# A change to a kernel

A Trainium2 kernel in raw Bass. Each change is traced through the code before it is run; then its result is given, and at the end why.

## The inputs

From the reference program:

~~~python
D_MODEL = 1024
BATCH = 1
SEQ = 256
DEPTH = 1
DEC_BATCH = 1
DEC_SEQ = 1024
PAST_LEN = 128
N_META = 16
D_MIX = D_MODEL
HG_WIDTH = D_MIX // 2
HG_HEADS = 4
HG_HEAD_DIM = HG_WIDTH // HG_HEADS
CONV_WIDTH = D_MIX - HG_WIDTH
CONV_KERNEL = 31
CONV_PAD = (CONV_KERNEL - 1) // 2
CHUNK = 32
META_PAD = (-N_META) % CHUNK
D_FF = 2816
FFN_RES = 0.5
Z_WIDTH = 5 * HG_WIDTH + 2 * CONV_WIDTH
RMS_EPS = 1e-6
LN_EPS = 1e-5
kernel_name = 'hymba_hgrn2_conformer_encoder'
_drawn_inputs = setup_inputs
def setup_inputs(seed: int = 0) -> dict:
    key = jax.random.key(seed)
    ks = jax.random.split(key, 24)
    f32 = jnp.float32
    def nrm(k, shape, scale):
        return jax.random.normal(k, shape, f32) * scale
    def gain(k, shape):
        return 1.0 + 0.02 * jax.random.normal(k, shape, f32)
    return {
        'x_prompt': nrm(ks[0], (BATCH, SEQ, D_MODEL), 1.0),
        'x_sample': nrm(ks[1], (DEC_BATCH, DEC_SEQ, D_MODEL), 1.0),
        'meta_tokens': nrm(ks[2], (N_META, D_MODEL), 1.0),
        'ffn1_norm': gain(ks[3], (DEPTH, D_MODEL)),
        'ffn1_w_gate': nrm(ks[4], (DEPTH, D_MODEL, D_FF), D_MODEL ** -0.5),
        'ffn1_w_up': nrm(ks[5], (DEPTH, D_MODEL, D_FF), D_MODEL ** -0.5),
        'ffn1_w_down': nrm(ks[6], (DEPTH, D_FF, D_MODEL), D_FF ** -0.5),
        'mix_norm': gain(ks[7], (DEPTH, D_MODEL)),
        'w_in': nrm(ks[8], (DEPTH, D_MODEL, Z_WIDTH), D_MODEL ** -0.5),
        'lb_logits': nrm(ks[9], (DEPTH + 1, 2, HG_WIDTH), 0.5),
        'hg_norm': gain(ks[10], (DEPTH, HG_WIDTH)),
        'conv_w': nrm(ks[11], (DEPTH, CONV_KERNEL, CONV_WIDTH), CONV_KERNEL ** -0.5),
        'conv_b': nrm(ks[12], (DEPTH, CONV_WIDTH), 0.02),
        'conv_ln_g': gain(ks[13], (DEPTH, CONV_WIDTH)),
        'conv_ln_b': nrm(ks[14], (DEPTH, CONV_WIDTH), 0.02),
        'w_out': nrm(ks[15], (DEPTH, D_MIX, D_MODEL), D_MIX ** -0.5),
        'ffn2_norm': gain(ks[16], (DEPTH, D_MODEL)),
        'ffn2_w_gate': nrm(ks[17], (DEPTH, D_MODEL, D_FF), D_MODEL ** -0.5),
        'ffn2_w_up': nrm(ks[18], (DEPTH, D_MODEL, D_FF), D_MODEL ** -0.5),
        'ffn2_w_down': nrm(ks[19], (DEPTH, D_FF, D_MODEL), D_FF ** -0.5),
        'final_norm': gain(ks[20], (D_MODEL,)),
    }
def setup_inputs(seed=0):
    import zlib
    import numpy as np
    out = dict(_drawn_inputs(seed))
    spreads = {}
    factors = {'ffn1_norm': 6.535,
     'mix_norm': 4.339,
     'lb_logits': 3.378,
     'hg_norm': 23.09,
     'conv_b': 33.768,
     'conv_ln_g': 200.0,
     'conv_ln_b': 200.0,
     'ffn2_norm': 22.413,
     'final_norm': 25.639}
    for name, (base, spread) in spreads.items():
        noise = np.random.default_rng([zlib.crc32(name.encode()), seed]).standard_normal(out[name].shape)
        drawn = base * np.exp(spread * noise) if base else spread * noise
        out[name] = __import__('jax').numpy.asarray(drawn.astype(out[name].dtype))
    for name, factor in factors.items():
        out[name] = (out[name] * factor).astype(out[name].dtype)
    return out
~~~

## The kernel

This version passes the check below. Parts that the changes do not touch are left out, as marked.

~~~python
from contextlib import ExitStack, contextmanager
import numpy as np
import concourse.bass as bass
from concourse import mybir
F32 = mybir.dt.float32
F32R = mybir.dt.float32r
U8 = mybir.dt.uint8
ACT = mybir.ActivationFunctionType
ALU = mybir.AluOpType
P = 128
META = 16
PROMPT = 256
SAMPLE = 1024
T = META + PROMPT + SAMPLE
DATA = PROMPT + SAMPLE
# ... lines 16 to 20 left out
W = 512
HEADS = 4
NCH = DATA // P
PCH = PROMPT // P
LEVELS = (1, 2, 4, 8, 16, 32, 64)
# ... lines 26 to 28 left out
LN_EPS = 1e-5
BUF = T * 4
GLU_LEN = META + PROMPT + PAD + META + SAMPLE + PAD
GLU_B = (GLU_LEN * 4 + 31) // 32 * 32
COUT_LEN = PROMPT + PAD + META + SAMPLE
# ... lines 34 to 37 left out
COL_PIECES = [(0, 512), (512, 1024), (1024, DATA)]
# ... lines 39 to 48 left out
for _name, _n in ([("v", len(V_PIECES)), ("diag", 3)] + [(h, 3) for h in LEVELS]
# ... lines 50 to 55 left out
REC_BASE = (3, 4)
PE_FIRST = [2, 2, 2, 2, 2, 2, 2, 2, 2, 2, 2, 2, 2, 2]
TAPS_BEFORE = {0: 2, 1: 2, 2: 2, 3: 2}
TAPS_NOW = {4: 3, 5: 2, 6: 2, 7: 3, 8: 2, 9: 2, 10: 3, 11: 2, 12: 2, 13: 2}
# ... lines 60 to 66 stand in the diff
    return 0 if c == PCH else c
class Count:
    def __init__(self):
        self.fixed, self.i, self.per = 0, None, 0
    def now(self, more=0):
        return self.fixed + more if self.i is None else self.i * self.per + (self.fixed + more)
    def add(self, n=1):
# ... lines 74 to 87 left out
def encoder(nc, x_prompt, x_sample, meta_tokens, ffn1_norm, ffn1_w_gate, ffn1_w_up, ffn1_w_down, mix_norm,
# ... lines 89 to 91 left out
    with ctx:
# ... lines 93 to 117 left out
        T1, T2 = at("T1", [T], F32, o_t1), at("T2", [T], F32, o_t2)
        XT = at("XT", [NCH, D], F32, o_hid)
        XM = at("XM", [D], F32, o_r)
        STG = at("STG", [P], F32, o_xl)
        CWS = at("CWS", [W], F32, o_xl + 512)
# ... lines 123 to 128 stand in the diff
        YB = at("YB", [HEADS, T], F32, o_xl)
        CR = at("CR", [4, T], F32, o_xl + HEADS * BUF)
        CSQ = at("CSQ", [4, T], F32, o_xh + HEADS * BUF)
        SQ0 = at("SQ0", [NCH, D], F32, o_xh)
# ... lines 133 to 135 left out
        for n, shape, dt, size in (("ident", [P], F32, 4), ("ones", [P], F32, 4), ("masks", [len(LEVELS), P], U8, 1),
                                   ("VM", [P], F32, 4), ("COL", [NVEC], F32, 4), ("CWT", [4, TAPS], F32, 4),
                                   ("LB", [8], F32, 4), ("OLB", [8], F32, 4), ("LBM", [8], F32, 4),
                                   ("FL", [2, NCH], F32, 4), ("RS", [NCH + 1], F32, 4), ("RH", [NCH], F32, 4)):
            small[n] = at(n, shape, dt, take(int(np.prod(shape)) * size))
        ident, ones, masks, VM, COL, CWT, LB, OLB, LBM, FL, RS, RH = (small[n] for n in (
            "ident", "ones", "masks", "VM", "COL", "CWT", "LB", "OLB", "LBM", "FL", "RS", "RH"))
        PS = ctx.enter_context(nc.psum_tensor("PS", [P, 4096], F32))
        SET = [PS[:, 0:1536], PS[:, 1536:3072]]
# ... lines 145 to 148 left out
        def sem(name):
            return ctx.enter_context(nc.semaphore(name))
        raw_loaded = [sem(f"raw_loaded{s}") for s in range(RING)]
        split_hi = [sem(f"split_hi{s}") for s in range(RING)]
        split_lo = [sem(f"split_lo{s}") for s in range(RING)]
        t_full = [sem(f"t_full{s}") for s in range(2)]
        t_free = [sem(f"t_free{s}") for s in range(2)]
        c_full = [sem(f"c_full{s}") for s in range(2)]
        c_free = [sem(f"c_free{s}") for s in range(2)]
        x_loaded = [sem(f"x_loaded{t}") for t in range(NCH + 1)]
        const_loaded, cw_loaded, masks_loaded = sem("const_loaded"), sem("cw_loaded"), sem("masks_loaded")
        ones_set, lb_exp, lb_step, pad_set = (sem(n) for n in (
            "ones_set", "lb_exp", "lb_step", "pad_set"))
        sq_ready, acc_ready, xh_ready, xl_ready, rms_ready, r_ready = (sem(n) for n in (
            "sq_ready", "acc_ready", "xh_ready", "xl_ready", "rms_ready", "r_ready"))
        rows_ready, ms_ready, diag_ready = sem("rows_ready"), sem("ms_ready"), sem("diag_ready")
        hms_ready, hdiag_ready = sem("hms_ready"), sem("hdiag_ready")
        silu_ready, prod_ready, hid_hi, hid_lo = (sem(n) for n in ("silu_ready", "prod_ready", "hid_hi", "hid_lo"))
        h_saved, y_saved, c_saved, c_back, y_back = (sem(n) for n in ("h_saved", "y_saved", "c_saved", "c_back", "y_back"))
        h_back = [sem(f"h_back{n}") for n in range(KD)]
        (glu_sig, glu_ready, conv_ready, q_sig, q_ready, f_sig, kf_raw, kf_ready, f_ready, fb_sig, kb_raw, kb_ready,
         fb_ready, g_sig, bks_ready, osq_ready, orms_ready, ors_ready, yn_ready, y_ready) = (sem(n) for n in (
             "glu_sig", "glu_ready", "conv_ready", "q_sig", "q_ready", "f_sig", "kf_raw", "kf_ready", "f_ready",
             "fb_sig", "kb_raw", "kb_ready", "fb_ready", "g_sig", "bks_ready", "osq_ready", "orms_ready",
             "ors_ready", "yn_ready", "y_ready"))
# ... lines 174 to 182 stand in the diff
        HEAD_SLOTS = [0, 1, 2, 0, 1, 2, 1]
        FFN_UNITS = 6 * GROUPS
        OUT_SLOTS = [n % RING for n in range(KD)]
        RESIDUAL = {n: H[:, n, META:T] for n in (0, 1, 2, 6, 7)}
        RESIDUAL.update({3: R[:, META:T], 4: GLU[:, 0:DATA], 5: COUT[:, 0:DATA]})
        FFN1_S0, FFN2_S0 = 0, KD % RING
        def ffn_counts(uses, tiles=None):
            return [(u, 4) for u in uses] + [(t, 12) for t in tiles or []]
        def head_counts(uses, tiles=None):
# ... lines 192 to 194 left out
        def _(sp):
            for t in range(NCH):
                src = x_prompt[0, t * P:(t + 1) * P, :] if t < PCH else x_sample[0, (t - PCH) * P:(t - PCH + 1) * P, :]
                sp.dma_start(XT[:, t, :], src).then_inc(x_loaded[t], 16)
            uses = [Count() for _ in range(RING)]
            def load(s, src, dst):
                sp.wait_ge(split_hi[s], uses[s].now())
                sp.wait_ge(split_lo[s], uses[s].now())
                sp.sem_inc(sp_passed, 1)
                sp.dma_start(dst(WR[:, s, :]), src).then_inc(raw_loaded[s], 16)
# ... lines 205 to 207 left out
            def ffn(w_gate, w_up, w_down, s0):
# ... lines 209 to 215 left out
                def down(j):
                    rows = w_down[0].rearrange("(g c p) n -> g p c n", c=2, p=P)
                    for half in range(2):
                        src = rows[bass.ds(j, 1), :, :, half * 512:(half + 1) * 512].rearrange("g p c n -> (g p) c n")
# ... lines 220 to 242 left out
            for t in range(NCH):
                sp.wait_ge(xo_ready[t % 2], t // 2 + 1)
                dst = y_prompt[0, t * P:(t + 1) * P, :] if t < PCH else y_sample[0, (t - PCH) * P:(t - PCH + 1) * P, :]
                sp.dma_start(dst, XO[:, t, :]).then_inc(out_stored, 16)
            sp.wait_ge(out_stored, 16 * NCH)
        @block.gpsimd
        def _(pool):
            pool.memset(ones[:], 1.0).then_inc(ones_set, 1)
            pool.sem_inc(sc_free, 1)
            pool.dma_start(ident[:], ident_d).then_inc(const_loaded, 16)
            for row, src in ((G_FFN1, ffn1_norm), (G_MIX, mix_norm), (G_FFN2, ffn2_norm),
                             (HGN, hg_norm), (CB, conv_b), (LNG, conv_ln_g), (LNB, conv_ln_b)):
                n = src.shape[1] // P
                pool.dma_start(STG[row:row + n, :], src.rearrange("a (k p) -> (a k) p", p=P)).then_inc(const_loaded, 16)
# ... lines 257 to 264 left out
            def save_c(i):
                pool.wait_ge(conv_ready, i + 1)
                pool.sem_inc(pool_passed, 1)
# ... lines 268 to 271 left out
            def save_y(i):
                pool.wait_ge(y_ready, i + 1)
                pool.sem_inc(pool_passed, 1)
# ... lines 275 to 277 left out
                pool.sem_inc(sc_free, 1)
            with pool.Fori(0, EARLY) as i:
# ... lines 280 to 282 left out
            pool.wait_ge(c_saved, 32 * EARLY)
            for n in range(EARLY):
                pool.dma_start(YB[:, n, META:T], ysave[n]).then_inc(y_back, 16)
            for n in range(EARLY):
                pool.dma_start(CR[:, n, META:T], csave[n]).then_inc(c_back, 16)
            def residual_back(n):
                pool.dma_start(RESIDUAL[n], hsave[n][:, META:T]).then_inc(h_back[n], 16)
# ... lines 290 to 299 stand in the diff
        @block.tensor
        def _(pe):
            uses = [Count() for _ in range(RING)]
            tiles = [Count(), Count()]
            def claim(s):
                pe.wait_ge(t_free[s], tiles[s].now())
                tiles[s].add()
            def unit(s):
                pe.wait_ge(split_lo[s], uses[s].now(1))
# ... lines 309 to 316 left out
            def columns_in(count0):
                for t in range(-1, NCH):
# ... lines 319 to 327 left out
                    mm.then_inc(t_full[s], 1)
            pieces = [Count(), Count()]
            def small_piece(b):
                pe.wait_ge(c_free[b], pieces[b].now(1))
                pieces[b].add()
                return CB_[b]
            def row_sums(n, lo):
                pe.wait_ge(acc_ready, (KD - 1) * n)
                bank = small_piece(0)
                for c in ([] if lo else ["meta"]) + list(range(NCH)):
                    a, b = chunk_cols(c)
                    col = NCH if c == "meta" else c
# ... lines 340 to 372 left out
            def ffn(lo, s0, xnorm, hid0):
# ... lines 374 to 383 left out
                def down(even, chunks, after=None):
                    pe.wait_ge(hid_lo, chunks)
                    for half in range(2):
                        slot = nxt()
                        unit(slot)
                        for q in range(4):
# ... lines 390 to 394 left out
                            mm.then_inc(t_full[s], 1)
# ... lines 396 to 405 left out
            def rec(stage, h, chunks_between):
                base = h * (PIECES // 2)
                def piece(name, n):
                    q = STAGE[name] + n
                    pe.wait_ge(c_free[q % 2], base + (REC_BASE[q % 2] + q // 2 + 1))
                    return CB_[q % 2], c_full[q % 2]
# ... lines 412 to 423 left out
                if stage == 0:
                    pe.wait_ge(bks_ready, h + 1)
                    for n, (c0, c1) in enumerate(CHUNK_PIECES):
                        bank, full = piece("diag", n)
                        for c in range(c0, c1):
                            a, b = chunk_cols(c)
                            mm = nc.tensor.matmul(bank[:, (c - c0) * P:(c - c0 + 1) * P], KS[:, a:b], Q[:, a:b],
                                                  start=True, stop=True)
                        mm.then_inc(full, 1)
                    chunks_between(1)
# ... lines 434 to 447 stand in the diff
                                                      start=True, stop=True)
                        mm.then_inc(full, 1)
                if stage == 7:
                    pe.wait_ge(level_up, 7 * h + 7)
                    for name, pieces, A in (("tf", TF_PIECES, AF), ("tb", TB_PIECES, AB)):
                        for n, cs in enumerate(pieces):
                            if (name, n) in (("tf", 2), ("tb", 1)):
                                chunks_between(1)
                            bank, full = piece(name, n)
# ... lines 457 to 509 left out
            nc.tensor.transpose(SET[0][:, 0:NVEC], STG[0:NVEC, :], ident[0:NVEC, 0:NVEC]).then_inc(t_full[0], 1)
# ... lines 511 to 515 left out
            mm.then_inc(t_full[1], 1)
# ... lines 517 to 519 left out
            def head(i, z, r):
                for pos in range(7):
# ... lines 522 to 528 left out
                    for half in range(2):
# ... lines 530 to 541 left out
                        if z and half == 0:
                            claim(s)
                        if r:
                            chunks_between(PE_FIRST[2 * pos + half])
                            rec(2 * pos + half, i - 1, chunks_between)
                        if z and pos == 6 and half == 1:
                            chunks_between(2)
                            rec("v", i, chunks_between)
                        chunks_between(4)
                    if z:
                        ends[0].then_inc(t_full[s], 1)
                    if first:
                        row_sums(1, 0)
# ... lines 555 to 567 stand in the diff
                    mm = nc.tensor.matmul(SET[0][:, a:b], ones[:], T1[:, META + a:META + b], start=True, stop=True)
                mm.then_inc(t_full[0], 1)
            for slot in range(14):
                out = EARLY_OUT.get(slot)
                left = [0, EARLY if out else 0]
                def chunks_between(n):
                    for k in range(left[0], min(left[0] + n, left[1])):
                        if k == 0:
                            claim(out[1])
                        if slot == min(EARLY_OUT):
                            unit(EARLY_SLOTS[k])
                            pe.wait_ge(xl_ready, 2 * KD + k + 1)
                        mm = product(out[1], (EARLY_SLOTS[k], out[0] * P), lambda a, b: XH[:, k, a:b],
                                     lambda a, b: XL[:, k, a:b], blocks(META), k == 0, k == EARLY - 1)
                        if k == EARLY - 1:
                            mm.then_inc(t_full[out[1]], 1)
# ... lines 584 to 601 stand in the diff
            def out_chunks(n, ks):
                for k in ks:
                    mm = product(n % 2, (OUT_SLOTS[n], (k - EARLY) * P), lambda a, b: XH[:, k, a:b],
                                 lambda a, b: XL[:, k, a:b], blocks(META), k == HEADS, k == EARLY)
                if EARLY in ks:
                    mm.then_inc(t_full[n % 2], 1)
            conv_ks = range(HEADS, KD)
            pe.wait_ge(xl_ready, 3 * KD - 1)
            for n in range(2):
                unit(OUT_SLOTS[n])
                claim(n % 2)
# ... lines 613 to 625 left out
        def _(act):
            uses = [Count() for _ in range(RING)]
            tiles = [Count(), Count()]
            def split(s, settled=True, n=1024):
                act.wait_ge(raw_loaded[s], uses[s].now(1) * 16)
                if settled:
                    for b in range(2):
                        act.wait_ge(t_full[b], tiles[b].now())
                nc.scalar.activation(WH[:, s, 0:n], WR[:, s, 0:n], ACT.Copy).then_inc(split_hi[s], 1)
                uses[s].add()
            def roots(n, lo):
# ... lines 637 to 639 left out
                nc.scalar.activation(RS[:, 0:NCH], RS[:, 0:NCH], ACT.Sqrt).then_inc(rms_ready, 1)
# ... lines 641 to 643 left out
            def squared(n, k, lo):
                if k >= 2:
                    act.wait_ge(acc_ready, (KD - 1) * (n - 1) + k - 1)
                nc.scalar.activation((T1 if k else T2)[:, lo:T], H[:, k, lo:T], ACT.Square).then_inc(sq_ready, 1)
# ... lines 648 to 658 left out
            def ffn(lo, s0, hid0, final_norm_, gain, more):
# ... lines 660 to 684 left out
                for half in range(2):
                    if half == 0 or more:
                        split(nxt())
                    for q in range(4):
                        b, k = q % 2, 4 * half + q
                        tiles[b].add()
                        act.wait_ge(t_free[b], tiles[b].now())
# ... lines 692 to 701 left out
            for t in range(-1, NCH):
# ... lines 703 to 705 left out
                else:
                    ins = nc.scalar.activation(SQ0[:, t, :], XT[:, t, :], ACT.Square, accum_out=RS[:, t:t + 1])
                if t == NCH - 1:
                    ins.then_inc(rows_ready, 1)
                s = (t + 1) % 2
                tiles[s].add()
                if s == 1:
                    act.wait_ge(t_full[s], tiles[s].now())
                    nc.scalar.activation(H[:, :, META + t * P:META + (t + 1) * P],
                                         SET[s][:, 0:D].rearrange("p (k n) -> p k n", k=KD), ACT.Copy).then_inc(t_free[s], 1)
            split(FFN1_S0, settled=False)
            act.wait_ge(t_free[0], tiles[0].now())
            act.wait_ge(t_free[1], tiles[1].now())
# ... lines 719 to 722 left out
            def rec(stage, h):
                base = h * (PIECES // 2)
                def piece(name, n):
                    q = STAGE[name] + n
                    act.wait_ge(c_full[q % 2], base + (REC_BASE[q % 2] + q // 2 + 1))
                    return CB_[q % 2], c_free[q % 2]
# ... lines 729 to 732 left out
                if stage == "v":
                    for n, cs in enumerate(V_PIECES):
                        bank, free = piece("v", n)
                        if cs[0] == "meta":
                            nc.scalar.activation(VM[0:META, :], bank[0:META, 0:P], ACT.Copy)
# ... lines 738 to 743 stand in the diff
                            bank, free = piece(name, n)
                            at0 = n * 4 * P
                            if cs[0] == "meta":
                                nc.scalar.activation(dst[0:META, 0:P], bank[0:META, 0:P], ACT.Copy)
                                cs, at0, bank = cs[1:], at0 + P, bank[:, P:512]
                            nc.scalar.activation(dst[:, at0:at0 + len(cs) * P], bank[:, 0:len(cs) * P],
                                                 ACT.Copy).then_inc(free, 1)
                if stage == 9:
                    for n, (c0, c1) in enumerate(CHUNK_PIECES):
                        bank, free = piece("out", n)
                        nc.scalar.activation(BF[:, META + c0 * P:META + c1 * P], bank[:, 0:(c1 - c0) * P],
                                             ACT.Copy).then_inc(free, 1)
                    read_out("out")
                    nc.scalar.activation(SC[:, META:T], BF[:, META:T], ACT.Square).then_inc(osq_ready, 1)
# ... lines 758 to 760 left out
            def head(i, z, r):
                for pos in range(7):
# ... lines 763 to 776 left out
                    if pos in (1, 3, 4, 5, 6):
                        act.wait_ge(t_free[s], tiles[s].now())
                    if pos == 1:
                        nc.scalar.activation(T2[:], T2[:], ACT.Sigmoid).then_inc(glu_sig, 1)
                    if pos == 3:
                        nc.scalar.activation(T2[:, META:T], T1[:, META:T], ACT.Sigmoid).then_inc(q_sig, 1)
# ... lines 783 to 786 left out
                    if pos == 6:
                        nc.scalar.activation(T2[:, META:T], T1[:, META:T], ACT.Sigmoid).then_inc(g_sig, 1)
            def forget(i, lo, A, sig, raw, ready, ld):
                nc.scalar.activation(T2[:, lo:T], T1[:, lo:T], ACT.Sigmoid).then_inc(sig, 1)
                nc.scalar.activation(A[:, lo:T], T1[:, lo:T], ACT.Sigmoid, scale=-1.0).then_inc(raw, 1)
                act.wait_ge(raw, i + 1)
                olb = OLB[:, i + ld:i + ld + 1] if isinstance(i, int) else OLB[:, bass.ds(i + ld, 1)]
                nc.scalar.activation(A[:, lo:T], A[:, lo:T], ACT.Copy, scale=olb).then_inc(ready, 1)
# ... lines 795 to 798 left out
            def hi_part(n, src):
                nc.scalar.activation(XH[:, n, META:T], src, ACT.Copy).then_inc(xh_ready, 1)
            def swish(n):
                if n < 3:
                    act.wait_ge(cn, n + 1)
                else:
                    act.wait_ge(t_free[0], tiles[0].now())
# ... lines 806 to 809 left out
            for slot in range(14):
                if slot == 0:
                    for k in range(1, EARLY):
                        split(EARLY_SLOTS[k])
                    act.wait_ge(y_back, 16 * EARLY)
                    for n in range(EARLY):
# ... lines 816 to 820 left out
                if slot in EARLY_OUT:
                    tiles[EARLY_OUT[slot][1]].add()
                if slot == 3:
                    act.wait_ge(conv_ready, HEADS)
# ... lines 825 to 834 stand in the diff
                            act.wait_ge(t_free[0], tiles[0].now())
                        nc.scalar.activation(CSQ[:, n, META:T], CR[:, n, META:T], ACT.Square).then_inc(csq, 1)
                if slot == 7:
                    act.wait_ge(cms_ready, 1)
                    nc.scalar.activation(RS[:, 0:NCH], RS[:, 0:NCH], ACT.Sqrt).then_inc(croot_ready, 1)
# ... lines 840 to 845 left out
            hi_part(EARLY, YB[:, EARLY, META:T])
            for n in range(KD):
# ... lines 848 to 852 left out
                act.wait_ge(t_free[n % 2], tiles[n % 2].now())
# ... lines 854 to 860 left out
            for t in range(1, NCH, 2):
                if t == 1:
                    act.wait_ge(r_ready, 4)
                    for b in range(2):
                        act.wait_ge(c_free[b], pieces[b].now(1))
                nc.scalar.activation(XO[:, t, :], XO[:, t, :], ACT.Copy, scale=RS[:, t:t + 1]).then_inc(xo_ready[1], 1)
        @block.vector
        def _(dve):
            uses = [Count() for _ in range(RING)]
            tiles = [Count(), Count()]
            tt, stt, ts = nc.vector.tensor_tensor, nc.vector.scalar_tensor_tensor, nc.vector.tensor_scalar
            def split(s, n=1024):
                uses[s].add()
                dve.wait_ge(split_hi[s], uses[s].now())
                tt(WL[:, s, 0:n], WR[:, s, 0:n], WH[:, s, 0:n].bitcast(F32), ALU.subtract).then_inc(split_lo[s], 1)
            def tile(s):
                tiles[s].add()
                dve.wait_ge(t_full[s], tiles[s].now())
# ... lines 879 to 883 left out
            def mean_squares(n, lo):
                if n:
                    src = small_piece(0)
                else:
                    dve.wait_ge(rows_ready, 1)
                    src = RS
# ... lines 890 to 905 left out
            def diagonals(dst, r, ready):
                three = [P, NCH, P]
                tt(dst[:, META:T].rearrange("p (c t) -> p c t", t=P),
                   ident[:].rearrange("p (c t) -> p c t", c=1).broadcast_to(three),
                   r.rearrange("p (c t) -> p c t", t=1).broadcast_to(three), ALU.mult).then_inc(ready, 1)
# ... lines 911 to 1027 left out
            def raise_level(l):
                h = 1 << l
                for d, (A, B) in enumerate(((AF, BF), (AB, BB))):
                    F = decays(l, d)
                    with_meta = d == 0 and 2 * h <= META
                    if d == 0 and h == META:
                        F = F[:, 1:]
                    pairs = F.rearrange("p (n two) -> p n two", two=2)
                    skip = META // (2 * h) if with_meta else 0
                    far, near = (1, 0) if d == 0 else (0, 1)
                    def spread(half, a):
                        v = pairs[:, a:, half:half + 1]
                        return v.broadcast_to([P, v.shape[1], h]) if h > 1 else v
                    a = blocks_of(A, 0 if with_meta else META, h)[:, :, near, :]
                    tt(a, a, spread(far, 0), ALU.mult)
                    b = blocks_of(B, META, h)[:, :, far, :]
                    tt(b, b, spread(near, skip), ALU.mult)
                    up = tt(decays(l + 1, d), pairs[:, :, 0], pairs[:, :, 1], ALU.mult)
                return up
            three = lambda v: v.rearrange("p (c t) -> p c t", t=P)
            def rec(stage, h, taps_between):
                base = h * (PIECES // 2)
                def piece(name, n):
                    q = STAGE[name] + n
                    before = REC_BASE[q % 2] + q // 2
                    dve.wait_ge(c_full[q % 2], base + (before + 1))
                    return CB_[q % 2], c_free[q % 2], base + (before + 2)
                if stage == "v":
                    if not isinstance(h, int):
                        dve.wait_ge(y_ready, h)
                    for ready in (q_ready, f_ready, fb_ready, kf_ready, kb_ready):
                        dve.wait_ge(ready, h + 1)
                    tt(BF[:, META:T], Q[:, META:T], FF[:, META:T], ALU.mult)
                    tt(BB[:, META:T], Q[:, META:T], FB[:, META:T], ALU.mult)
                    tt(KS[:, META:T], AF[:, META:T], AB[:, META:T], ALU.add).then_inc(bks_ready, 1)
                if stage == 0:
                    dve.wait_ge(sc_free, h + 1)
                    taps_between(1)
                    for n, (c0, c1) in enumerate(CHUNK_PIECES):
                        bank, free, _ = piece("diag", n)
# ... lines 1068 to 1073 stand in the diff
                            taps_between(1)
                        bank, free, _ = piece(LEVELS[stage], n)
                        dve.sem_inc(dve_passed, 1)
# ... lines 1077 to 1087 stand in the diff
                    for n, gs in enumerate(G_PIECES):
                        bank, free, freed = piece("g", n)
                        for j, (d, c) in enumerate(gs):
                            g = bank[:, j * P:(j + 1) * P]
                            last = j == len(gs) - 1
                            dve.wait_ge(*prev)
                            if c == "meta" or (d, c) in (("b", PCH - 1), ("b", NCH - 1)):
                                dst = KS[:, 0:P] if d == "f" else AF[:, (c - 1) * P:c * P]
                                ins = nc.vector.tensor_copy(dst, g)
                            elif d == "f":
                                ins = stt(KS[:, (c + 1) * P:(c + 2) * P], KS[:, state_f(c) * P:(state_f(c) + 1) * P],
                                          FL[:, 0, c:c + 1], g, ALU.mult, ALU.add)
                            else:
                                ins = stt(AF[:, (c - 1) * P:c * P], AF[:, c * P:(c + 1) * P], FL[:, 1, c:c + 1], g,
                                          ALU.mult, ALU.add)
                            if last:
                                ins.then_inc(free, 1)
                                prev = (free, freed)
                            else:
                                ins.then_inc(state_step, 1)
                                steps += 1
                                prev = (state_step, h * (len(ALL_G) - len(G_PIECES)) + steps)
                if stage == 10:
                    taps_between(1)
                    bank, free, freed = piece("ss", 0)
                    ts(RH[:], bank[:, 0:NCH], 1.0 / P, RMS_EPS, ALU.mult, ALU.add).then_inc(free, 1)
                    dve.wait_ge(free, freed)
                    dve.sem_inc(hms_ready, 1)
                if stage == 11:
                    taps_between(1)
                    dve.wait_ge(orms_ready, h + 1)
                    nc.vector.reciprocal(RH[:], RH[:]).then_inc(ors_ready, 1)
                    dve.wait_ge(ors_ready, h + 1)
                    diagonals(KS, RH[:], hdiag_ready)
                if stage == 12:
                    taps_between(1)
                    hgn = COL[:, HGN + h:HGN + h + 1] if isinstance(h, int) else COL[:, bass.ds(h + HGN, 1)]
                    for n, (a, b) in enumerate(COL_PIECES):
                        bank, free, freed = piece("rb", n)
                        o = BF[:, META + a:META + b]
                        stt(o, o, hgn, bank[:, 0:b - a], ALU.mult, ALU.mult).then_inc(free, 1)
                    dve.wait_ge(free, freed)
                    y = YB[:, h, META:T] if isinstance(h, int) else SC[:, META:T]
                    tt(y, BF[:, META:T], GS[:, META:T], ALU.mult).then_inc(y_ready, 1)
            def tap(i, j):
                src = GLU[:, 1 + j:1 + j + COUT_LEN]
# ... lines 1134 to 1144 left out
            def evacuate(i, pos, taps_between):
# ... lines 1146 to 1156 left out
                if pos == 1:
# ... lines 1158 to 1162 left out
                    tt(GLU[:, GLU_S + META:GLU_S + META + SAMPLE], T1[:, META + PROMPT:T], T2[:, META + PROMPT:T],
                       ALU.mult).then_inc(glu_ready, 1)
                if pos == 3:
                    dve.wait_ge(q_sig, i + 1)
                    tt(Q[:, lo:T], T1[:, lo:T], T2[:, lo:T], ALU.mult).then_inc(q_ready, 1)
                if pos in (4, 5):
                    sig, F, ready, ld = ((f_sig, FF, f_ready, 0), (fb_sig, FB, fb_ready, HEADS))[pos - 4]
# ... lines 1170 to 1172 left out
                    ts(F[:, lo:T], T2[:, lo:T], olb, lb, ALU.mult, ALU.add).then_inc(ready, 1)
# ... lines 1174 to 1203 left out
            dve.wait_ge(pad_set, 2)
            head(0, "first", False)
            with looped(dve, 1, HEADS, head_counts(uses, tiles)) as i:
                head(i, "z", True)
# ... lines 1208 to 1216 stand in the diff
                def taps_between(n):
                    for _ in range(min(n, stop - at_tap[0])):
                        tap(HEADS - 1, at_tap[0])
# ... lines 1220 to 1227 stand in the diff
                if slot in (0, 1):
                    split(EARLY_SLOTS[slot + 1])
                if slot in (1, 2):
                    for n in ((0,), (1, 2))[slot - 1]:
                        lo_part(n, YB[:, n, META:T], n + 1)
                if slot in EARLY_OUT:
                    n, s = EARLY_OUT[slot]
                    tile(s)
                    dve.wait_ge(h_back[n], 16)
# ... lines 1237 to 1251 stand in the diff
                    dve.wait_ge(t_free[0], tiles[0].now())
# ... lines 1253 to 1261 stand in the diff
            for b in range(2):
                pieces[b].add(HEADS * PIECES // 2)
            for n in range(2):
                split(OUT_SLOTS[n], LATE * P)
            lo_part(EARLY, YB[:, EARLY, META:T], KD)
            for n in range(KD):
# ... lines 1268 to 1272 left out
                tt(H[:, n, META:T], SET[n % 2][:, 0:DATA], RESIDUAL[n], ALU.add).then_inc(t_free[n % 2], 1)
# ... lines 1274 to 1281 left out
            for t in range(0, NCH, 2):
                if t == 0:
                    for b in range(2):
                        dve.wait_ge(c_free[b], pieces[b].now(1))
                ts(XO[:, t, :], XO[:, t, :], RS[:, t:t + 1], None, ALU.mult).then_inc(xo_ready[0], 1)
# ... lines 1287 to 1307 left out
~~~

## The check

Each version is built for the chip and then run in the instruction-level simulator with its race detector on. The run must end, and the outputs must be finite and agree with the reference within bounds. A version can fail by a data race, a semaphore race, a deadlock, NaN or inf, wrong values, a read of memory that it has not written, or a refusal by the build. The simulator fills memory that was never written with NaN and refuses most reads of bytes that still belong to an earlier tile. The race detector takes semaphore waits and drains, with what follows from them, as order. Queue order serves between TensorE's matmuls and transposes, except in the row-tile case below; on another engine it does not order a compute instruction's write after an earlier compute instruction's read, whatever the distance. It also counts as data races, when nothing orders them, two engines on one PSUM bank and 32-partition quadrant, reads included; two matmuls from different row tiles of one tiling mode into one bank and quadrant; and two Pool instructions in which different Q7 cores both read or both write the same 16 partitions, the cores being counted from each operand's start partition. A wait on an engine's compute instruction covers its earlier compute instructions. Most reads of SBUF or PSUM bytes last written under another tensor's name are refused, padding included.

## Change 1, to the kernel above

~~~diff
--- before.py
+++ after.py
@@ -60,7 +60,7 @@
 assert sum(TAPS_BEFORE.values()) + sum(TAPS_NOW.values()) == TAPS
 EARLY = HEADS - 1
 TAPS_LAST = {0: 3, 1: 3, 2: 2}
-EARLY_OUT = {3: (7, 0), 4: (0, 1), 5: (3, 1), 6: (4, 1), 7: (5, 1), 10: (1, 1), 11: (2, 0), 12: (6, 1)}
+EARLY_OUT = {3: (7, 1), 4: (3, 1), 5: (4, 1), 6: (5, 1), 9: (0, 1), 10: (1, 1), 11: (2, 0), 12: (6, 1)}
 EARLY_SLOTS = [0, 2, 1]
 LATE = KD - EARLY
 def state_f(c):
@@ -123,6 +123,7 @@
         MS = at("MS", [len(LEVELS), P], F32, o_xl + 4096)
         Q, FF, FB, AF, AB, BF, BB, VT = (at(n, [T], F32, o_h + k * BUF)
                                          for k, n in enumerate(("Q", "FF", "FB", "AF", "AB", "BF", "BB", "VT")))
+        MA, MB = FB, Q
         VTOK, GS, SC, KS = (at(n, [T], F32, o_hid + k * BUF) for k, n in enumerate(("VTOK", "GS", "SC", "KS")))
         GLU = at("GLU", [GLU_LEN], F32, o_hid + 4 * BUF)
         COUT = at("COUT", [GLU_LEN], F32, o_hid + 4 * BUF + GLU_B)
@@ -174,9 +175,10 @@
         sc_free = sem("sc_free")
         sp_passed, dve_passed, pool_passed = sem("sp_passed"), sem("dve_passed"), sem("pool_passed")
         level_up, tap_done, state_step = sem("level_up"), sem("tap_done"), sem("state_step")
+        merged = sem("merged")
         conv_taken, cxc, csq, cn, cact = (sem(n) for n in ("conv_taken", "cxc", "csq", "cn", "cact"))
-        cmean_ready, cdiag_ready, cms_ready, croot_ready = (sem(n) for n in (
-            "cmean_ready", "cdiag_ready", "cms_ready", "croot_ready"))
+        cinv_ready, cdiag_ready, cms_ready, croot_ready = (sem(n) for n in (
+            "cinv_ready", "cdiag_ready", "cms_ready", "croot_ready"))
         fin_ready, out_stored = sem("fin_ready"), sem("out_stored")
         xo_ready = [sem("xo_ready0"), sem("xo_ready1")]
         block = ctx.enter_context(nc.Block())
@@ -290,10 +292,11 @@
             residual_back(3)
             pool.wait_ge(level_up, 7 * EARLY + 1)
             residual_back(7)
-            residual_back(0)
             pool.wait_ge(conv_taken, 1)
             residual_back(4)
             residual_back(5)
+            pool.wait_ge(cms_ready, 1)
+            residual_back(0)
             pool.wait_ge(osq_ready, HEADS)
             for n in (1, 2, 6):
                 residual_back(n)
@@ -434,14 +437,18 @@
                 if stage in range(len(LEVELS)):
                     hh = LEVELS[stage]
                     if stage:
-                        pe.wait_ge(level_up, 7 * h + stage)
+                        pe.wait_ge(merged, (len(LEVELS) - 1) * h + stage)
                     for n, (c0, c1) in enumerate(CHUNK_PIECES):
                         if n == 2:
                             chunks_between(1)
                         bank, full = piece(hh, n)
                         for c in range(c0, c1):
                             a, b = chunk_cols(c)
-                            out = bank[:, (c - c0) * P:(c - c0 + 1) * P].rearrange("p (n two h) -> p n two h", two=2, h=hh)
+                            out = bank[:, (c - c0) * P:(c - c0 + 1) * P]
+                            if stage:
+                                mm = nc.tensor.matmul(out, MA[:, a:b], MB[:, a:b], start=True, stop=True)
+                                continue
+                            out = out.rearrange("p (n two h) -> p n two h", two=2, h=hh)
                             for A, B, half in ((AF, BF, 1), (AB, BB, 0)):
                                 rhs = B[:, a:b].rearrange("p (n two h) -> p n two h", two=2, h=hh)
                                 mm = nc.tensor.matmul(out[:, :, half, :], A[:, a:b], rhs[:, :, half, :],
@@ -555,13 +562,17 @@
             head(0, "first", False)
             with looped(pe, 1, HEADS, head_counts(uses, tiles)) as i:
                 head(i, "z", True)
-            def channel_sums(src):
-                claim(0)
+            def channel_sums(ns):
+                for n in ns:
+                    for a, b in COL_PIECES:
+                        mm = nc.tensor.matmul(SET[0][:, a:b], ones[:], CR[:, n, META + a:META + b], start=n == 0, stop=n == 3)
+                return mm
+            def square_sums(ns):
                 for c in range(NCH):
                     a, b = chunk_cols(c)
-                    for n in range(4):
-                        mm = nc.tensor.matmul(SET[0][:, c:c + 1], src[:, n, a:b], ones[:, 0:1], start=n == 0, stop=n == 3)
-                mm.then_inc(t_full[0], 1)
+                    for n in ns:
+                        mm = nc.tensor.matmul(SET[0][:, c:c + 1], CSQ[:, n, a:b], ones[:, 0:1], start=n == 0, stop=n == 3)
+                return mm
             def spread_c():
                 claim(0)
                 for a, b in COL_PIECES:
@@ -584,18 +595,22 @@
                     left[0] = min(left[0] + n, left[1])
                 rec(slot, HEADS - 1, chunks_between)
                 chunks_between(EARLY)
+                if slot == 2:
+                    pe.wait_ge(c_back, 16 * EARLY)
+                    claim(0)
+                    channel_sums(range(EARLY))
                 if slot == 4:
-                    pe.wait_ge(c_back, 16 * EARLY)
                     pe.wait_ge(conv_taken, 1)
-                    channel_sums(CR)
-                if slot == 5:
-                    pe.wait_ge(cdiag_ready, 1)
-                    spread_c()
+                    channel_sums([EARLY]).then_inc(t_full[0], 1)
+                if slot == 6:
+                    claim(0)
+                    pe.wait_ge(csq, 2)
+                    square_sums((0, 1))
                 if slot == 7:
                     pe.wait_ge(csq, 4)
-                    channel_sums(CSQ)
+                    square_sums((2, 3)).then_inc(t_full[0], 1)
                 if slot == 8:
-                    pe.wait_ge(cdiag_ready, 2)
+                    pe.wait_ge(cdiag_ready, 1)
                     spread_c()
             for b in range(2):
                 pieces[b].add(HEADS * PIECES // 2)
@@ -738,6 +753,14 @@
                             cs, bank = cs[1:], bank[:, P:512]
                         nc.scalar.activation(VTOK[:, cs[0] * P:(cs[-1] + 1) * P], bank[:, 0:len(cs) * P],
                                              ACT.Copy).then_inc(free, 1)
+                if stage in range(len(LEVELS) - 1):
+                    act.wait_ge(level_up, 7 * h + (stage + 1))
+                    hh = LEVELS[stage + 1]
+                    for dst, src, half in ((MA, AF, 0), (MB, BB, 0), (MB, BF, 1), (MA, AB, 1)):
+                        to, of = (v[:, META:T].rearrange("p (n two h) -> p n two h", two=2, h=hh)[:, :, half, :]
+                                  for v in (dst, src))
+                        ins = nc.scalar.activation(to, of, ACT.Copy)
+                    ins.then_inc(merged, 1)
                 if stage == 7:
                     for name, pieces, dst in (("tf", TF_PIECES, FF), ("tb", TB_PIECES, FB)):
                         for n, cs in enumerate(pieces):
@@ -825,10 +848,10 @@
                     nc.scalar.activation(CR[:, 3, META:META + PROMPT], COUT[:, 0:PROMPT], ACT.Copy)
                     nc.scalar.activation(CR[:, 3, META + PROMPT:T], COUT[:, COUT_LEN - SAMPLE:COUT_LEN],
                                          ACT.Copy).then_inc(conv_taken, 1)
-                if slot in (4, 5, 7, 8):
+                if slot in (4, 7, 8):
                     tiles[0].add()
-                if slot == 6:
-                    for n in range(4):
+                if slot in (4, 5):
+                    for n in ((0, 1), (2, 3))[slot - 4]:
                         if n < 3:
                             act.wait_ge(cxc, n + 1)
                         else:
@@ -1068,6 +1091,10 @@
                         tt(three(SC[:, META + c0 * P:META + c1 * P]), three(bank[:, 0:(c1 - c0) * P]),
                            ident[:].rearrange("p (c t) -> p c t", c=1).broadcast_to([P, c1 - c0, P]),
                            ALU.mult).then_inc(free, 1)
+                raise_first = stage in range(1, len(LEVELS)) and isinstance(h, int)
+                if raise_first:
+                    dve.wait_ge(merged, (len(LEVELS) - 1) * h + stage)
+                    raise_level(stage).then_inc(level_up, 1)
                 if stage in range(len(LEVELS)):
                     for n, (c0, c1) in enumerate(CHUNK_PIECES):
                         if n == 2:
@@ -1077,11 +1104,12 @@
                         nc.vector.copy_predicated(three(SC[:, META + c0 * P:META + c1 * P]),
                                                   masks[:, stage:stage + 1, :].broadcast_to([P, c1 - c0, P]),
                                                   three(bank[:, 0:(c1 - c0) * P])).then_inc(free, 1)
-                    if stage:
-                        dve.wait_ge(level_up, 7 * h + stage)
-                    else:
-                        dve.wait_ge(bks_ready, h + 1)
-                    raise_level(stage).then_inc(level_up, 1)
+                    if not raise_first:
+                        if stage:
+                            dve.wait_ge(level_up, 7 * h + stage)
+                        else:
+                            dve.wait_ge(bks_ready, h + 1)
+                        raise_level(stage).then_inc(level_up, 1)
                 if stage == 8:
                     prev = (level_up, 7 * h + 7)
                     steps = 0
@@ -1208,9 +1236,13 @@
             def lo_part(n, src, count):
                 dve.wait_ge(xh_ready, 2 * KD + count)
                 tt(XL[:, n, META:T], src, XH[:, n, META:T].bitcast(F32), ALU.subtract).then_inc(xl_ready, 1)
-            def by_token(op, ns, ready):
+            def less_mean(ns):
                 for n in ns:
-                    tt(CR[:, n, META:T], CR[:, n, META:T], SET[0][:, 0:DATA], op).then_inc(ready if n < 3 else t_free[0], 1)
+                    stt(CR[:, n, META:T], SET[0][:, 0:DATA], -1.0 / W, CR[:, n, META:T], ALU.mult, ALU.add)\
+                        .then_inc(cxc if n < 3 else t_free[0], 1)
+            def over_deviation(ns):
+                for n in ns:
+                    tt(CR[:, n, META:T], CR[:, n, META:T], SET[0][:, 0:DATA], ALU.mult).then_inc(cn if n < 3 else t_free[0], 1)
             at_tap = [sum(TAPS_NOW.values())]
             for slot in range(14):
                 stop = at_tap[0] + TAPS_LAST.get(slot, 0)
@@ -1220,8 +1252,8 @@
                         at_tap[0] += 1
                 if slot == 8:
                     dve.wait_ge(croot_ready, 1)
-                    nc.vector.reciprocal(RS[:, 0:NCH], RS[:, 0:NCH]).then_inc(cmean_ready, 1)
-                    dve.wait_ge(cmean_ready, 2)
+                    nc.vector.reciprocal(RS[:, 0:NCH], RS[:, 0:NCH]).then_inc(cinv_ready, 1)
+                    dve.wait_ge(cinv_ready, 1)
                     diagonals(T1, RS[:, 0:NCH], cdiag_ready)
                 rec(slot, HEADS - 1, taps_between)
                 taps_between(TAPS)
@@ -1237,15 +1269,9 @@
                     tt(RESIDUAL[n], SET[s][:, 0:DATA], RESIDUAL[n], ALU.add).then_inc(t_free[s], 1)
                 if slot == 4:
                     tile(0)
-                    ts(RS[:, 0:NCH], SET[0][:, 0:NCH], 1.0 / W, None, ALU.mult).then_inc(t_free[0], 1)
-                    dve.wait_ge(t_free[0], tiles[0].now())
-                    dve.sem_inc(cmean_ready, 1)
-                    diagonals(T1, RS[:, 0:NCH], cdiag_ready)
+                    less_mean((0, 1))
                 if slot == 5:
-                    tile(0)
-                    by_token(ALU.subtract, (0, 1), cxc)
-                if slot == 6:
-                    by_token(ALU.subtract, (2, 3), cxc)
+                    less_mean((2, 3))
                 if slot == 7:
                     tile(0)
                     ts(RS[:, 0:NCH], SET[0][:, 0:NCH], 1.0 / W, LN_EPS, ALU.mult, ALU.add).then_inc(t_free[0], 1)
@@ -1253,9 +1279,9 @@
                     dve.sem_inc(cms_ready, 1)
                 if slot == 8:
                     tile(0)
-                    by_token(ALU.mult, (0, 1), cn)
+                    over_deviation((0, 1))
                 if slot == 9:
-                    by_token(ALU.mult, (2, 3), cn)
+                    over_deviation((2, 3))
                 if slot in (10, 11):
                     for n in ((0, 1), (2, 3))[slot - 10]:
                         lo_part(HEADS + n, CR[:, n, META:T], EARLY + n + 1)
~~~

### Trace

1. The hunks in order.
 - `EARLY_OUT`: residual 7 moves to SET[1] at slot 3; 3, 4, 5 move one slot earlier or later; 0 goes to slot 9.
 - `MA, MB = FB, Q`: Python aliases, no new tensor.
 - Semaphores: `merged` is new, `cmean_ready` becomes `cinv_ready`.
 - Pool: `residual_back(0)` moves behind `cms_ready` >= 1.
 - PE levels 1 to 6: one matmul from MA, MB, waiting on `merged`.
 - PE: `channel_sums` over COL_PIECES into SET[0]; `square_sums` in columns 0 to 9 of SET[0], split over slots 6 and 7.
 - ACT `rec`: four copies into MA and MB in stages 0 to 5, then `merged`. CSQ squares move to slots 4 and 5.
 - DVE: `raise_first` for the last head; `less_mean`, `over_deviation`; the token mean by diagonals is gone.

2. EARLY_OUT and residual 0. The SET[1] outputs stand at slots 3, 4, 5, 6, 9, 10, 12; the SET[0] one is slot 11. The statistics hold SET[0] from slot 2 to 5, from 6 to 7, and from 8 to 9. RESIDUAL[0] is `H[:, 0, META:T]`, the bytes of Q and so of MB. Does the load land while MB is live? Pool waits for `cms_ready`, set by DVE in slot 7, after DVE met `c_full` of every stage 6 piece. PE's last MB read is behind those, and slot 9 waits `h_back[0]`. Closed.

3. The meaning of the merge. For hh = 2, MA has AF in half 0 and AB in half 1; MB has BB in half 0 and BF in half 1. Entry (key half 0, query half 1) is AF with BF; entry (key half 1, query half 0) is AB with BB. Those are the cross pairs that the two old matmuls supplied. The other quadrants of the block are for the mask to leave out. Shapes agree: DATA = 1280 divides by 2·hh up to 128. Copies are F32 SBUF to SBUF, legal on ScalarE. The names are unchanged tensors, so no foreign-name read arises.

4. Are Q and FB free at the first merge? Q is read by the `diag` matmuls in stage 0. ACT waits `level_up` >= 7h+1; DVE posts it after `c_full` of the stage 0 pieces, which PE issued after `diag`. Closed for Q. Where `decays` keeps its levels is left out; raise 0 is complete at that count.

5. In the looped heads, does the next head's Q write at pos 3 hit MB? DVE writes it after that pos's tile, whose `t_full` follows PE's work of stage 6. MB's last read is in stage 6. That closes.

6. MA and MB reuse in the looped heads, stage s. `h` is not an int, so `raise_first` is false. PE waits `merged` 6h+s and reads MA, MB. DVE meets `c_full` of all three pieces, then raises and posts `level_up` 7h+s+1. ACT waits for that count before overwriting. The chain PE reads → `c_full` → DVE → `level_up` → ACT holds at s = 1, 3 and 5.

7. The last head, h = 3. Here `raise_first = stage in range(1, len(LEVELS)) and isinstance(h, int)` is true. By hand for stage 1:
 - ACT in stage 0 waits `level_up` >= 22, writes level 1 operands, posts `merged` = 19.
 - PE in stage 1 waits `merged` >= 19 and starts `matmul(out, MA[:, a:b], MB[:, a:b])`.
 - DVE in stage 1 waits `merged` >= 19, runs `raise_level(1)`, posts `level_up` = 23, and only afterwards calls `piece(...)`, which waits `c_full`.
 - ACT in stage 1 waits `level_up` >= 23 and writes MA and MB with level 2 operands.

8. Does anything put PE's stage 1 reads before ACT's stage 1 writes? ACT's only wait there is `act.wait_ge(level_up, 7 * h + (stage + 1))`. The DVE work behind 23 includes `c_full` of stage 0 pieces, none of stage 1. `merged` is ACT's own. The printed ACT lines for slots 1 and 2 hold no PE wait; lines 816 to 820 and 729 to 732 are left out. None of the printed waits orders the pair.

9. Could the schedule protect it anyway? Stage 1 has three pieces over two banks. PE's third piece waits `c_free` of the first, which DVE posts in a copy queued behind `raise_level(1)`. So PE's third piece reads MA and MB only after DVE finished the raise, the very moment ACT is released. Nothing orders those matmuls against ACT's four copies. The same holds at s = 2 (PE on `merged` 20, ACT on 24) and up to s = 5. Stage 6 has no following merge. Engines synchronise only through semaphores, as the overview page of the Trainium skill says. This is an unordered read and write in SBUF.

10. And AF, BF under the early raise? DVE waits `merged` 6h+s, after ACT has read them, and PE no longer reads them in stages above 0. Closed.

11. LayerNorm sums. `channel_sums` gives each bank one start, on n == 0, for its full piece: columns 0-511, 512-1023, 1024-1279. Slot 2 does n = 0 to 2 and slot 4 adds n = 3 with start false; no other start touches those banks. The bits survive. `less_mean` in slots 4 and 5 reads one PSUM operand and frees at n = 3. Its waits close: `cxc` counts 3 and `t_free[0]` the fourth.

12. `square_sums((0, 1))` in slot 6: column 0 gets n = 0 with start, then n = 1; column 1 gets n = 0 with start, and so on to column 9. All ten columns lie in the one bank of SET[0]. The PSUM page of the Trainium skill states that a starting matmul clears the written bits over the whole 2 KiB bank for its quadrants. After slot 6 only column 9's bit is set. In slot 7, n = 2 with start false on column 0 finds the bit clear and overwrites; n = 3 adds. Columns 0 to 8 lose the squares of n = 0 and 1, so the deviation is wrong for nine of ten chunks. The old loop finished all four n per column before the next start. By that rule this is a wrong-values fault on every schedule.

13. Remaining places. `cinv_ready` is posted once and waited at 1. `cdiag_ready` now reaches 1 in slot 8, which is PE's new wait. Pool: 4 and 5 wait `conv_taken`, posted in slot 3, before their DVE uses in slots 5 and 6; no cycle. Both close.

14. Weighing. Two faults stand: the MA/MB overwrite in the last head from slot 1 on, unordered on printed lines, and the lost partial squares in slots 6 and 7. The first comes earlier in the run and the race detector reports it regardless of timing; the value fault would only show at the comparison. The forecast is a data race, with wrong values behind it.

Verdict before the run: it fails with a data race (chance of passing: 3 in 100).

### Result

The version failed with a data race.

~~~text
RaceCondition: Single-core race (core 0)
WRITE(FB_67) without proper synchronization with prior op READ(FB_67) which is PE instruction #7450, but this WRITE is only synchronized with PE instructions through #7449.
Prior Instruction I-3610 :  PE Matmult wait:S[c_free1]>=75 out=[dt.float32@PS_set+3584:[[4096, 128], [1, 128]]] in=[dt.float32@Q_65_set+16:[[1296, 128], [1, 128]], dt.float32@FB_67_set+16:[[1296, 128], [1, 128]]] start_tensor_calc=True stop_tensor_calc=True tile_size=(128, 128) tile_position=(0, 0) 
Current Instruction I-6541 : ACT Activation wait:S[level_up]>=23 out=[dt.float32@FB_67_set+16:[[1296, 128], [8, 160], [1, 4]]] in=[dt.float32@AF_68_set+16:[[1296, 128], [8, 160], [1, 4]], 0, 1, 0] func=ActivationFunctionType.Copy 
~~~

## Trying a fix

Steps 7 to 9 found it: `level_up` >= 23 releases ACT's `FB` (MA) write beside PE #7450, a matmul likely of stage 1's third piece; ACT is ordered only through #7449. ACT needs that piece's `c_full`. Step 12's per-column start is mended too.

~~~diff
--- before.py
+++ after.py
@@ -572,5 +572,5 @@
                     a, b = chunk_cols(c)
                     for n in ns:
-                        mm = nc.tensor.matmul(SET[0][:, c:c + 1], CSQ[:, n, a:b], ones[:, 0:1], start=n == 0, stop=n == 3)
+                        mm = nc.tensor.matmul(SET[0][:, c:c + 1], CSQ[:, n, a:b], ones[:, 0:1], start=c == n == 0, stop=n == 3)
                 return mm
             def spread_c():
@@ -756,4 +756,5 @@
                 if stage in range(len(LEVELS) - 1):
                     act.wait_ge(level_up, 7 * h + (stage + 1))
+                    piece(LEVELS[stage], 2)
                     hh = LEVELS[stage + 1]
                     for dst, src, half in ((MA, AF, 0), (MB, BB, 0), (MB, BF, 1), (MA, AB, 1)):
~~~

ACT now overwrites MA and MB only after the stage's last matmul. PE's third piece needs DVE's first copy, not this merge, so no cycle appears, and later `c_full` posts wait for `merged`. One start clears the squares' bank once; each other column overwrites first and then adds across slots 6 and 7. The remaining risk is a hidden hazard in left-out lines, chiefly where `decays` lives or how the masks stand. Chance of passing: 80 in 100.

The patched version stopped with an error in the simulator.

~~~text
RuntimeError: I-3873: start=False matmul into PS outside an open accumulation group in that PSUM bank (none started, already stopped, or the data belongs to another group): missing start=True?
~~~

### A second try, on top of the first

The run got past the `FB` race, so that cause and its wait hold; the second edit fell short. The message refuses a start=False matmul into PS; it names neither column nor slot. Likely it is in `square_sums`: only column 0's n = 0 opened a group, so column 1's n = 0 in slot 6 already wrote with start=False, and in slot 7 column 0's n = 3 stopped the group with nine columns still to add. The change's split of each column over two slots set this off. A repair must open and stop a group per column within one slot, yet keep the first half's data. Slot 6 therefore sums into columns 0 to 9 and slot 7 into 10 to 19; a start clears bits, not data. DVE adds the halves, with a `cinv_ready` wait between its two operations.

~~~diff
--- before.py
+++ after.py
@@ -572,5 +572,7 @@
                     a, b = chunk_cols(c)
                     for n in ns:
-                        mm = nc.tensor.matmul(SET[0][:, c:c + 1], CSQ[:, n, a:b], ones[:, 0:1], start=c == n == 0, stop=n == 3)
+                        col = ns[0] // 2 * NCH + c
+                        mm = nc.tensor.matmul(SET[0][:, col:col + 1], CSQ[:, n, a:b], ones[:, 0:1],
+                                              start=n == ns[0], stop=n == ns[-1])
                 return mm
             def spread_c():
@@ -1255,5 +1257,5 @@
                     dve.wait_ge(croot_ready, 1)
                     nc.vector.reciprocal(RS[:, 0:NCH], RS[:, 0:NCH]).then_inc(cinv_ready, 1)
-                    dve.wait_ge(cinv_ready, 1)
+                    dve.wait_ge(cinv_ready, 2)
                     diagonals(T1, RS[:, 0:NCH], cdiag_ready)
                 rec(slot, HEADS - 1, taps_between)
@@ -1276,5 +1278,7 @@
                 if slot == 7:
                     tile(0)
-                    ts(RS[:, 0:NCH], SET[0][:, 0:NCH], 1.0 / W, LN_EPS, ALU.mult, ALU.add).then_inc(t_free[0], 1)
+                    ts(RS[:, 0:NCH], SET[0][:, 0:NCH], 1.0 / W, LN_EPS, ALU.mult, ALU.add).then_inc(cinv_ready, 1)
+                    dve.wait_ge(cinv_ready, 1)
+                    stt(RS[:, 0:NCH], SET[0][:, NCH:2 * NCH], 1.0 / W, RS[:, 0:NCH], ALU.mult, ALU.add).then_inc(t_free[0], 1)
                     dve.wait_ge(t_free[0], tiles[0].now())
                     dve.sem_inc(cms_ready, 1)
~~~

Each column now has its own start and stop with no other group opened between them, the pattern the original sums passed with. The twenty columns fit SET[0]'s first bank, and each DVE operation takes one PSUM input. `cinv_ready` reaches 1 in slot 7 and 2 in slot 8, matching its waits; `t_free[0]` still gains one. What remains is a fault later in the run, in values or left-out lines, which no run has reached yet. Chance of passing: 83 in 100.

The patched version passed the check.

The pass bears out both repairs together; no run tested the squares hunk alone, and the patched version was not run on a chip. The patch cures the race and the lost sums. It gives up the last head's overlap of ACT's merge with PE's reads and adds a DVE operation. "A repair must open and stop a group per column" overstates: PSUM allows one start for the bank; the simulator refused that first try, in which column 0's n = 3 likely stopped the group with nine columns still to add. "A matmul likely of stage 1's third piece" is wrong: the message's operands begin at column 16, which is META, so PE #7450 is the matmul of chunk 0 in stage 1's first piece. The wait for the third piece's `c_full` covers it, because PE issues that piece last. "The change's split of each column over two slots set this off" is not shown: the first try's own `start=c == n == 0` already made column 1's first matmul in slot 6 a start=False one, where the change had a start.

## Why change 1 failed

The rule, from the Trainium skill's overview: engines are ordered only by semaphores. In the looped heads DVE met all three `c_full` before posting `level_up`, and that protected the reads. In the last head `raise_first` posts it before any of them, so none of stage 1's pieces is ordered before ACT's copies. The message names the first piece; a chip would be harmed most plainly at the third, which can read level 4 operands in place of level 2 ones. For the squares, the PSUM page's rule decides: a start clears its whole bank's written bits.

The trace in hindsight. The forecast was right, and steps 7 to 9 decided it.

Two side statements are false. Step 1, "3, 4, 5 move one slot earlier or later": they move from slots 5, 6, 7 to 4, 5, 6, all earlier. Step 10, "PE no longer reads them in stages above 0": stage 7 reads AF and AB for `tf` and `tb`, behind `level_up` 7h+7.

Step 12's second fault recounts correctly by the chip's rule: columns 0 to 8 lose n = 0 and 1. It was not run as written. Step 14 says it "would only show at the comparison"; the first try's run shows that the simulator also refuses some start=False matmuls outside an open group, so it might have stopped the run sooner. The patched version gives each half of the squares its own ten columns, and DVE adds the two.

Steps 4 and 8 leaned on left-out lines. The message settles step 8; the patched version, which keeps FB as MA, settles step 4.

To carry over. When an update is moved ahead of its engine's waits on a consumer, check every other engine that used the update's semaphore as proof that the consumer had finished reading a reused buffer. When a PSUM accumulation over several columns of one bank is split, check whether a later column's start clears the bits of an earlier open column.
